# A change to a kernel

A Trainium2 kernel in raw Bass. Each change is traced through the code before it is run; then its result is given, and at the end why.

## The inputs

From the reference program:

~~~python
D_MODEL = 1024
BATCH = 1
SEQ = 512
DEPTH = 2
DEC_BATCH = 1
DEC_SEQ = 32
PAST_LEN = 1024
CHUNK = 64
N_A_LAYERS = DEPTH // 2
N_B_LAYERS = DEPTH - N_A_LAYERS
POOL_WINDOWS = (2, 4, 8, 16)
N_POOL_GROUPS = len(POOL_WINDOWS)
POOL_GROUP_DIM = D_MODEL // N_POOL_GROUPS
POOL_BUF = max(POOL_WINDOWS) - 1
N_HEADS = 16
HEAD_DIM = D_MODEL // N_HEADS
KV_WIDTH = N_HEADS * HEAD_DIM
ATTN_SCALE = HEAD_DIM ** -0.5
QBLOCK = 128
FORGET_BIAS = 2.0
N_EXPERTS = 16
N_EXPERT_GROUPS = 4
EXPERTS_PER_GROUP = N_EXPERTS // N_EXPERT_GROUPS
TOP_K = 2
D_EXPERT = D_MODEL // 2
EPS = 1e-6
NEG_INF = -1e30
kernel_name = 'yoco_pool_fox_moe_stream_step'
_drawn_inputs = setup_inputs
def setup_inputs(seed: int = 0) -> dict:
    key = jax.random.key(seed)
    ks = jax.random.split(key, 32)
    def nrm(k, shape, s):
        return s * jax.random.normal(k, shape, jnp.float32)
    return {
        'x_prompt': nrm(ks[0], (BATCH, SEQ, D_MODEL), 1.0),
        'x_sample': nrm(ks[1], (DEC_BATCH, DEC_SEQ, D_MODEL), 1.0),
        'cache_pool': nrm(ks[2], (N_A_LAYERS, DEC_BATCH, POOL_BUF, D_MODEL), 1.0),
        'cache_k': nrm(ks[3], (DEC_BATCH, PAST_LEN, N_HEADS, HEAD_DIM), 1.0),
        'cache_v': nrm(ks[4], (DEC_BATCH, PAST_LEN, N_HEADS, HEAD_DIM), 1.0),
        'cache_logf': jax.nn.log_sigmoid(FORGET_BIAS + nrm(ks[5], (DEC_BATCH, PAST_LEN, N_HEADS), 0.5)),
        'c_prompt': nrm(ks[6], (BATCH, D_MODEL), 1.0),
        'c_sample': nrm(ks[7], (DEC_BATCH, D_MODEL), 1.0),
        'ada_w': nrm(ks[8], (DEPTH, D_MODEL, 6 * D_MODEL), 0.5 * D_MODEL ** -0.5),
        'ada_b': nrm(ks[9], (DEPTH, 6 * D_MODEL), 0.02),
        'norm_g': 1.0 + nrm(ks[10], (DEPTH, 2, D_MODEL), 0.02),
        'w_pool': nrm(ks[11], (N_A_LAYERS, N_POOL_GROUPS, POOL_GROUP_DIM, POOL_GROUP_DIM), POOL_GROUP_DIM ** -0.5),
        'pool_scale': 1.0 + nrm(ks[12], (N_A_LAYERS, D_MODEL), 0.1),
        'kv_ada_w': nrm(ks[13], (D_MODEL, 2 * D_MODEL), 0.5 * D_MODEL ** -0.5),
        'kv_ada_b': nrm(ks[14], (2 * D_MODEL,), 0.02),
        'kv_norm': 1.0 + nrm(ks[15], (D_MODEL,), 0.02),
        'w_kvf': nrm(ks[16], (D_MODEL, 2 * KV_WIDTH + N_HEADS), D_MODEL ** -0.5),
        'b_f': FORGET_BIAS + nrm(ks[17], (N_HEADS,), 0.5),
        'k_norm': 1.0 + nrm(ks[18], (HEAD_DIM,), 0.02),
        'w_q': nrm(ks[19], (N_B_LAYERS, D_MODEL, KV_WIDTH), D_MODEL ** -0.5),
        'q_norm': 1.0 + nrm(ks[20], (N_B_LAYERS, HEAD_DIM), 0.02),
        'w_o': nrm(ks[21], (N_B_LAYERS, KV_WIDTH, D_MODEL), KV_WIDTH ** -0.5),
        'w_router': nrm(ks[22], (D_MODEL, N_EXPERTS), D_MODEL ** -0.5),
        'b_router': nrm(ks[23], (N_EXPERTS,), 0.01),
        'w_gate': nrm(ks[24], (DEPTH, N_EXPERTS, D_MODEL, D_EXPERT), D_MODEL ** -0.5),
        'w_up': nrm(ks[25], (DEPTH, N_EXPERTS, D_MODEL, D_EXPERT), D_MODEL ** -0.5),
        'w_down': nrm(ks[26], (DEPTH, N_EXPERTS, D_EXPERT, D_MODEL), D_EXPERT ** -0.5),
    }
def setup_inputs(seed=0):
    import zlib
    import numpy as np
    out = dict(_drawn_inputs(seed))
    spreads = {}
    factors = {'cache_logf': 8.0, 'k_norm': 2.834, 'q_norm': 8.0}
    for name, (base, spread) in spreads.items():
        noise = np.random.default_rng([zlib.crc32(name.encode()), seed]).standard_normal(out[name].shape)
        drawn = base * np.exp(spread * noise) if base else spread * noise
        out[name] = jnp.asarray(drawn.astype(out[name].dtype))
    for name, factor in factors.items():
        out[name] = (out[name] * factor).astype(out[name].dtype)
    return out
~~~

## The kernel

This version passes the check below. Parts that the changes do not touch are left out, as marked.

~~~python
import concourse.bass as bass
from concourse import mybir
from contextlib import ExitStack
def bass_yoco_stream_step(
    nc, x_prompt, x_sample, cache_pool, cache_k, cache_v, cache_logf, c_prompt, c_sample,
    ada_w, ada_b, norm_g, w_pool, pool_scale, kv_ada_w, kv_ada_b, kv_norm, w_kvf, b_f,
    k_norm, w_q, q_norm, w_o, w_router, b_router, w_gate, w_up, w_down,
    y_prompt, y_sample, pool_prompt, k_prompt, v_prompt, logf_prompt,
    pool_sample, k_sample, v_sample, logf_sample,
):
    fp32, bf16, i32 = mybir.dt.float32, mybir.dt.bfloat16, mybir.dt.int32
    ALU, ACT, AX = mybir.AluOpType, mybir.ActivationFunctionType, mybir.AxisListType
    P = 128
    D = x_prompt.shape[2]
    SEQ, DEC = x_prompt.shape[1], x_sample.shape[1]
    PAST = cache_k.shape[1]
    NH, HD = cache_k.shape[2], cache_k.shape[3]
    NE = w_router.shape[1]
# ... lines 19 to 24 left out
    EPS, NEG = 1e-6, -1e30
    KC = D // P
    KE = DE // P
    TP = SEQ // P
    TS = TP
    NT = TP + 1
    TOK = SEQ + DEC
    NPAIR = NH // 2
    CT = PAST // P
    NF = TP + CT + 1
    SCALE = HD ** -0.5
    rows = [P] * TP + [DEC]
    col = [t * P for t in range(NT)]
    NASSIGN = 2 * TOK
    NOV = NASSIGN // P
    XROWS = NASSIGN + P
    YROWS = NE * P + NOV * P
    ada_d = nc.dram_tensor("ada_d", (2, 14 * D), fp32, kind="Internal").ap()
    xs_d = nc.dram_tensor("xs_d", (XROWS, D), fp32, kind="Internal").ap()
    ys_d = nc.dram_tensor("ys_d", (YROWS, D), fp32, kind="Internal").ap()
    f_d = nc.dram_tensor("f_d", (NF * NH, P), fp32, kind="Internal").ap()
# ... lines 46 to 54 left out
    proj_src = ([kvf_v[:, :, 512 * c:512 * (c + 1)] for c in range(4)]
# ... lines 56 to 60 left out
    G_SLOT, U_SLOT, D_SLOT = 0, 2, 4
    NPE = NE // 2
# ... lines 63 to 69 stand in the diff
        def sb(name, shape, dt=fp32):
            return ctx.enter_context(nc.sbuf_tensor(name, shape, dt))
        def sem(name):
            return ctx.enter_context(nc.semaphore(name))
        x = sb("x", [P, NT, D])
        h = sb("h", [P, NT, D])
        hT_raw = sb("hT_raw", [P, KC * TOK])
        ring = sb("ring", [P, 6, 4096])
        mod = sb("mod", [P, 3, 2, D])
        gainb = sb("gainb", [P, D])
        hT = hT_raw[:, :].rearrange("p (k t) -> p k t", k=KC)
        partT = hT_raw[:, 0:TOK]
# ... lines 82 to 85 left out
        hf = h[:, :, :].rearrange("p t d -> p (t d)")
# ... lines 87 to 92 left out
        rf = ring[:, :, :].rearrange("p s n -> p (s n)")
        kk = rf[:, 8192:8192 + NT * D].rearrange("p (t d) -> p t d", t=NT)
# ... lines 95 to 115 stand in the diff
        smask = sb("smask", [P, DEC])
# ... lines 117 to 124 left out
        cs = sb("cs", [P, 2, KC])
# ... lines 126 to 128 left out
        eps = sb("eps", [P, 1])
# ... lines 130 to 132 left out
        knb = sb("knb", [P, HD])
        qnb = sb("qnb", [P, HD])
# ... lines 135 to 174 left out
        ss = bandf[:, 1024:1024 + NT * NH].rearrange("p (t n) -> p t n", t=NT)
# ... lines 176 to 179 left out
        pb = [ctx.enter_context(nc.psum_tensor(f"pb{i}", [P, 512], fp32)) for i in range(8)]
# ... lines 181 to 185 left out
        slot_loaded = [sem(f"slot{i}_loaded") for i in range(6)]
        unit_used = sem("unit_used")
# ... lines 188 to 193 stand in the diff
        bias_loaded = [sem(f"adab{i}_loaded") for i in range(2)]
        ada_staged = sem("ada_staged")
        ada_stored = [sem(f"ada{i}_stored") for i in range(7)]
        ab_loaded = sem("ab_loaded")
        a_ready = sem("a_ready")
        g_loaded = sem("g_loaded")
# ... lines 200 to 206 stand in the diff
        root_ready = sem("root_ready")
# ... lines 208 to 214 left out
        tr_act = sem("tr_act")
        tr_dve = sem("tr_dve")
        logits_done = sem("logits_done")
# ... lines 218 to 232 left out
        proj_done = sem("proj_done")
        proj_act = sem("proj_act")
        proj_dve = sem("proj_dve")
        f_done = sem("f_done")
        part_done = sem("part_done")
        part_copied = sem("part_copied")
# ... lines 239 to 249 left out
        nfb_loaded = sem("nfb_loaded")
        kv_out = sem("kv_out")
        qk_ss = sem("qk_ss")
        qk_root = sem("qk_root")
        qk_ready = sem("qk_ready")
# ... lines 255 to 304 left out
        def bc(ap, n, axis):
            a = ap.unsqueeze(axis)
            shape = list(a.shape)
            shape[axis] = n
            return a.to_broadcast(shape)
        block = ctx.enter_context(nc.Block())
        STAGES = [(0, 1, norm_g[0, 0]), (3, 4, norm_g[0, 1]), (6, 7, kv_norm), (8, 9, norm_g[1, 0]),
# ... lines 312 to 317 left out
        def _(sp):
            def load(slot, src):
                dst = ring[:, slot, :]
                if len(src.shape) == 3:
                    dst = dst.rearrange("p (k n) -> p k n", k=src.shape[1])
                sp.dma_start(dst, src).then_inc(slot_loaded[slot], 16)
# ... lines 324 to 336 left out
            def experts(layer):
# ... lines 338 to 341 left out
                def first(kind, e):
                    view, slot = {"g": (wg_v, G_SLOT + e), "u": (wu_v, U_SLOT + e), "d": (wd_v, D_SLOT + e)}[kind]
# ... lines 344 to 350 stand in the diff
                    load(slot, w(view, e))
                def turn(e, par):
                    sp.wait_ge(E.gate, e + (e0 - 1))
                    load(G_SLOT + par, w(wg_v, e))
                    sp.wait_ge(E.down, 2 * e + (2 * e0 - 4))
# ... lines 356 to 362 stand in the diff
                    first(kind, int(e))
# ... lines 364 to 392 left out
            sp.wait_ge(proj_dve, 2 * NT)
            sp.dma_start(v_prompt[0].rearrange("(t p) h d -> p t (h d)", p=P), vv[:, 0:TP, :]).then_inc(kv_out, 16)
            sp.dma_start(v_sample[0].rearrange("p h d -> p (h d)"), vv[0:DEC, TS, :]).then_inc(kv_out, 16)
            sp.wait_ge(lf_ready, 1)
            sp.dma_start(logf_prompt[0].rearrange("(t p) h -> p t h", p=P), LF[:, 0:TP, :]).then_inc(kv_out, 16)
            sp.dma_start(logf_sample[0], LF[0:DEC, NF - 1, :]).then_inc(kv_out, 16)
            sp.wait_ge(qk_ready, NT)
            sp.dma_start(k_prompt[0].rearrange("(t p) h d -> p t (h d)", p=P), kk[:, 0:TP, :]).then_inc(kv_out, 16)
# ... lines 401 to 407 stand in the diff
                dst = y_prompt[0, t * P:(t + 1) * P, :] if t < TP else y_sample[0]
                sp.dma_start(dst, x[0:rows[t], t, :]).then_inc(out_stored, 16)
            sp.wait_ge(kv_out, 16 * 6)
# ... lines 411 to 413 left out
        def _(pool):
            g = nc.gpsimd
            count = [0]
            def link(ins):
                count[0] += 1
                ins.then_inc(chain_p, 1)
                pool.wait_ge(chain_p, count[0])
# ... lines 421 to 458 left out
            def load_ab(m):
                shift, scale, gain = STAGES[m]
# ... lines 461 to 472 left out
            def load_g(i):
# ... lines 474 to 477 left out
                g.dma_start(mod[:, 2, 0, :], ada_d[0:1, v * D:(v + 1) * D].to_broadcast([P, D])).then_inc(g_loaded, 16)
                g.dma_start(mod[0:DEC, 2, 1, :], ada_d[1:2, v * D:(v + 1) * D].to_broadcast([DEC, D])).then_inc(g_loaded, 16)
            load_ab(0)
            load_g(0)
            pool.wait_ge(a_ready, 1)
# ... lines 483 to 495 stand in the diff
                            out=xs_d[:, :], out_offset=bass.IndirectOffsetOnAxis(ap=posi[0:rows[t], 0, r, t:t + 1], axis=0),
                            in_=h[0:rows[t], t, :], in_offset=None).then_inc(scattered, 16)
# ... lines 498 to 507 left out
                def step(e, par, more):
# ... lines 509 to 514 left out
                    dst = ys_d[row:row + P, :] if isinstance(e, int) else ys_d[bass.ds(row, P), :]
                    g.dma_start(dst, ysb[:, par, :]).then_inc(y_stored[par], 16)
# ... lines 517 to 527 stand in the diff
                        g.dma_start(xg[:, 0, :], xs_d[bass.ds(off, P), :]).then_inc(ov_x[layer], 16)
                        pool.wait_ge(ov_act[layer], 4 * j + 4)
                        pool.wait_ge(ov_dve[layer], 3 * j + 3)
                        g.dma_start(ys_d[bass.ds(j * P + NE * P, P), :], ysb[:, 0, :]).then_inc(ov_y[layer], 16)
                        pool.wait_ge(ov_y[layer], 16 * j + 16)
                for t in range(NT):
                    for r in range(2):
                        g.indirect_dma_start(
                            out=yg[0:rows[t], t, r, :], out_offset=None, in_=ys_d[:, :],
                            in_offset=bass.IndirectOffsetOnAxis(ap=posi[0:rows[t], 1, r, t:t + 1], axis=0),
                        ).then_inc(yg_loaded[t], 16)
# ... lines 539 to 549 stand in the diff
            for gi in range(4):
                if gi == 1:
                    pool.wait_ge(at_o, TP * NH)
# ... lines 553 to 556 left out
                g.dma_start(cv[b], cvv[gi]).then_inc(sa_loaded[b], 16)
                for j in range(4):
                    src = fv[gi, j, TP:NF, :].unsqueeze(0)
# ... lines 560 to 567 left out
        def _(pe):
            T = nc.tensor
            def ada(grp, units=range(4)):
                bank = pb[grp % 2]
                if grp >= 2 and units[0] == 0:
                    pe.wait_ge(ada_staged, grp - 1)
                for u in units:
                    n = 4 * grp + u
                    pe.wait_ge(slot_loaded[ada_slot[n]], 16 * (n // 6 + 1))
                    w = ring[:, ada_slot[n], :].rearrange("p (k j n) -> p k j n", k=2, j=4)
                    for k in range(2):
                        for j in range(4):
                            last = T.matmul(bank[32 * j:32 * j + 32, :], cT[:, 2 * u + k, :], w[:, k, j, :],
                                            start=(u == 0 and k == 0), stop=(u == 3 and k == 1),
                                            tile_position=(0, 32 * j))
                    last.then_inc(unit_used, 1)
            def transposes(src, idx, srcready, half_cols, tiles=range(NT)):
                for t in tiles:
                    srcready(t)
                    for b in range(2):
                        s = idx * NT + t
                        if s:
                            pe.wait_ge((tr_act, tr_dve)[b], s)
                        for c in range(4):
                            last = T.transpose(pb[2 + b][:, c * P:c * P + rows[t]], half_cols(src, t, 4 * b + c),
                                               ident[0:rows[t], 0:rows[t]])
                        last.then_inc(tr_done, 1)
            def by_stride(src, t, k):
                return src[0:rows[t], t, k:D:KC]
            def by_chunk(src, t, k):
# ... lines 598 to 604 stand in the diff
                            k = j * KC // 4 + i
                            last = T.matmul(bank[32 * j:32 * j + 32, 0:n], wrf[:, k, :, :].rearrange("p a e -> p (a e)"),
                                            hT[:, k, c0:c0 + n], start=(i == 0), stop=(i == KC // 4 - 1),
                                            tile_position=(0, 32 * j))
# ... lines 609 to 615 stand in the diff
                for t in range(NT) if layer == 0 else range(TP - 1, NT):
                    h_transposed(6 * layer, 4 * layer or 1, t)
# ... lines 618 to 624 stand in the diff
                T.matmul(pb[6][:, 128:128 + NT * NE], tri_s[:, :], m, start=True, stop=True)
                T.matmul(pb[7][:, 128:128 + NT * NE], ones[:, :], m, start=True, stop=True).then_inc(rank_done, 1)
            def pe_tx(S, i, b, par):
                for half, done in enumerate((S.xt_act, S.xt_dve)):
                    if not (isinstance(i, int) and i + b == 0):
                        pe.wait_ge(done, i + b)
# ... lines 631 to 751 left out
            for t in range(NT):
# ... lines 753 to 755 left out
                for b in range(2):
# ... lines 757 to 763 left out
                                            start=(k == 0), stop=(k == 1))
# ... lines 765 to 816 stand in the diff
            with pe.Fori(0, NPAIR) as j:
# ... lines 818 to 831 left out
                def turn(n):
# ... lines 833 to 858 left out
            with pe.Fori(0, 2) as gp:
                for par in range(2):
# ... lines 861 to 880 left out
                    T.transpose(pb[2][0:DEC, 0:P], Ss[:, PAST:SK], ident[:, :]).then_inc(sa_t, 1)
# ... lines 882 to 887 left out
            transposes(oo, 5, lambda t: None, by_stride)
# ... lines 889 to 902 stand in the diff
            route(1)
            ranks(1)
            experts(1)
        @block.scalar
        def _(act):
# ... lines 908 to 917 left out
            def load_bias(grp):
                src = (ada_b[0], grp * 2048) if grp < 3 else (kv_ada_b, 0) if grp == 3 else (ada_b[1], (grp - 4) * 2048)
                if grp >= 2:
                    act.wait_ge(ada_staged, grp - 1)
                for s in range(2):
                    A.dma_start(adab[s:P:32, grp % 2, :],
                                src[0][src[1]:src[1] + 2048].rearrange("(j n) -> j n", j=4)).then_inc(bias_loaded[grp % 2], 16)
            def store_ada(grp):
                act.wait_ge(ada_staged, grp + 1)
                for s in range(2):
                    A.dma_start(ada_d[s, grp * 2048:(grp + 1) * 2048].rearrange("(j n) -> j n", j=4),
                                stage[s:P:32, grp % 2, :]).then_inc(ada_stored[grp], 16)
# ... lines 930 to 940 left out
            def copy_transposed(idx, dst, tiles=range(NT)):
                for t in tiles:
                    act.wait_ge(tr_done, 2 * (idx * NT + t) + 1)
                    A.activation(dst[:, 0:4, col[t]:col[t] + rows[t]],
                                 pb[2][:, :].rearrange("p (c t) -> p c t", c=4)[:, :, 0:rows[t]],
                                 ACT.Copy).then_inc(tr_act, 1)
# ... lines 947 to 963 left out
            for t in range(NT):
                for b in range(2):
# ... lines 966 to 968 left out
                    A.activation(diffT[:, 4 * b:4 * b + 4, 0:rows[t]],
                                 pb[2 + b][:, :].rearrange("p (c t) -> p c t", c=4)[:, :, 0:rows[t]],
                                 ACT.Copy).then_inc(mix_diffT, 1)
                if t:
                    root_of_mixed(t - 1)
# ... lines 974 to 988 stand in the diff
                e0 = layer * NE
                def copy_x(S, i, b, par, with_wait=True):
# ... lines 991 to 993 left out
                    A.activation(xgT[:, par, 0:4, :], pb[0][:, :].rearrange("p (c t) -> p c t", c=4),
                                 ACT.Copy).then_inc(S.xt_act, 1)
# ... lines 996 to 1036 left out
                for t in range(NT):
                    act.wait_ge(yg_loaded[t], 32 * (layer + 1))
                    A.activation(yg[0:rows[t], t, 0, :], yg[0:rows[t], t, 0, :], ACT.Copy,
                                 scale=wts[0:rows[t], 0, t:t + 1]).then_inc(yg_scaled, 1)
                    if layer == 0:
                        if t >= 2:
                            copy_transposed(1, hT, [t - 2])
                        if t:
# ... lines 1045 to 1050 stand in the diff
            act.wait_ge(combined, NT)
            square_root(3, TS)
            copy_transposed(1, hT, [TP - 1])
            def copy_proj(c, dst):
                u, t = divmod(c, NT)
                act.wait_ge(proj_done, c + 1)
                if t < TP:
                    last = A.activation(dst[u // 2][:, t, 512 * (u % 2):512 * (u % 2) + 512], pb[4 + c % 2][:, :], ACT.Copy)
                else:
                    for j in range(4):
# ... lines 1061 to 1103 stand in the diff
                    A.activation(nfh[:, s, :], nfb[:, bass.ds(2 * j + s, 1), :, :].rearrange("p o t k -> p (o t k)"),
                                 ACT.Copy).then_inc(at_nf, 1)
# ... lines 1106 to 1110 left out
                def out(n):
# ... lines 1112 to 1114 left out
                    A.activation(oo[:, b, bass.ds(j * 2 * HD + s * HD, HD)], pb[6 + n % 2][:, 0:HD], ACT.Copy,
                                 scale=rs[:, n, 1:2]).then_inc(at_o, 1)
# ... lines 1117 to 1151 left out
        def _(dve):
            V = nc.vector
            n_chain = [0]
            def link(ins):
                n_chain[0] += 1
                ins.then_inc(chain_v, 1)
                dve.wait_ge(chain_v, n_chain[0])
# ... lines 1159 to 1165 left out
            def stage_ada(grp):
                if grp >= 2:
                    dve.wait_ge(ada_stored[grp - 2], 32)
                dve.wait_ge(bias_loaded[grp % 2], 32 * (grp // 2 + 1))
                dve.wait_ge(unit_used, 4 * (grp + 1))
                V.tensor_tensor(stage[:, grp % 2, :], pb[grp % 2][:, :], adab[:, grp % 2, :], ALU.add).then_inc(ada_staged, 1)
# ... lines 1172 to 1190 left out
            def norm_tile(m, n_root, t):
                r, s = rows[t], t // TP
                if n_root:
                    dve.wait_ge(root_ready, NT * (n_root - 1) + t + 1)
                    link(V.reciprocal(rstd[0:r, t:t + 1], rstd[0:r, t:t + 1]))
                V.scalar_tensor_tensor(out=h[0:r, t, :], in0=x[0:r, t, :], scalar=rstd[0:r, t:t + 1],
                                       in1=mod[0:r, 0, s, :], op0=ALU.mult, op1=ALU.mult).then_inc(norm_mul, 1)
                dve.wait_ge(norm_mul, NT * m + t + 1)
                V.tensor_tensor(h[0:r, t, :], h[0:r, t, :], mod[0:r, 1, s, :], ALU.add).then_inc(h_ready, 1)
            def copy_transposed(idx, dst, tiles=range(NT)):
                for t in tiles:
                    dve.wait_ge(tr_done, 2 * (idx * NT + t) + 2)
                    V.tensor_copy(dst[:, 4:8, col[t]:col[t] + rows[t]],
                                  pb[3][:, :].rearrange("p (c t) -> p c t", c=4)[:, :, 0:rows[t]]).then_inc(tr_dve, 1)
# ... lines 1205 to 1227 left out
            V.memset(t5[:, 1, :], 0.0).then_inc(g_free, 1)
# ... lines 1229 to 1235 stand in the diff
                link(V.tensor_reduce(out, a, axis=AX.X, op=op))
# ... lines 1237 to 1333 left out
            def experts(layer):
# ... lines 1335 to 1379 left out
                for t in range(NT):
# ... lines 1381 to 1387 left out
                    if layer == 0 and t >= 2:
                        copy_transposed(1, hT, [t - 2])
# ... lines 1390 to 1397 stand in the diff
            V.memset(t5[:, 1, :], 0.0).then_inc(g_free, 1)
            norm_tile(2, 3, TS)
            copy_transposed(1, hT, [TP - 1])
            def copy_proj(c):
                u, t = divmod(c, NT)
                dve.wait_ge(proj_done, c + 1)
                dst = (kk, vv, qq)[u // 2]
                if t < TP:
                    last = V.tensor_copy(dst[:, t, 512 * (u % 2):512 * (u % 2) + 512], pb[4 + c % 2][:, :])
                else:
                    for j in range(4):
# ... lines 1409 to 1434 stand in the diff
            V.tensor_tensor(z[:, 0:TP, :], zp[:, 0:TP, :], bc(bfb[:, :], TP, 1), ALU.add)
            link(V.tensor_tensor(z[0:DEC, TS, :], zp[0:DEC, TS, :], bfb[0:DEC, :], ALU.add))
            V.scalar_tensor_tensor(out=za[:, :, :], in0=z[:, :, :], scalar=-1.0, in1=z[:, :, :],
                                   op0=ALU.mult, op1=ALU.max).then_inc(f_abs, 1)
# ... lines 1439 to 1442 left out
            V.scalar_tensor_tensor(out=LF[0:DEC, NF - 1, :], in0=z[0:DEC, TS, :], scalar=0.0, in1=za[0:DEC, TS, :],
# ... lines 1444 to 1459 stand in the diff
                tt(tF[:, t, :], tF[:, t, :], tF[:, t - 1, :], ALU.add)
# ... lines 1461 to 1463 left out
            link(V.tensor_copy(Fs[:, 0, :], c6[:, 0, :]))
# ... lines 1465 to 1473 stand in the diff
            dve.wait_ge(tr_act, NT * 5)
# ... lines 1475 to 1579 left out
def kernel(**inputs):
# ... lines 1581 to 1591 left out
    B, S, D = shape['x_prompt']
    BD, SD, _ = shape['x_sample']
    LA, _, PB, _ = shape['cache_pool']
    H, HD = shape['cache_k'][2:]
# ... lines 1596 to 1602 left out
~~~

## The check

Each version is built for the chip and then run in the instruction-level simulator with its race detector on. The run must end, and the outputs must be finite and agree with the reference within bounds. A version can fail by a data race, a semaphore race, a deadlock, NaN or inf, wrong values, a read of memory that it has not written, or a refusal by the build. The simulator fills memory that was never written with NaN and refuses most reads of bytes that still belong to an earlier tile.

## Change 1, to the kernel above

~~~diff
--- before.py
+++ after.py
@@ -63,7 +63,7 @@
     ada_slot = [n % 6 for n in range(NADA)]
     before0 = [ada_slot.count(s) for s in range(6)]
     before_proj = [n + NPE for n in before0]
-    before1 = [n + (3, 3, 1, 1, 0, 0)[s] for s, n in enumerate(before_proj)]
+    before1 = [n + (4, 4, 0, 0, 0, 0)[s] for s, n in enumerate(before_proj)]
     MOE_BEFORE = [before0, before1]
     ctx = ExitStack()
     with ctx:
@@ -95,21 +95,22 @@
         qq = rf[:, 13312:13312 + NT * D].rearrange("p (t d) -> p t d", t=NT)
         vv = rf[:, 18432:18432 + NT * D].rearrange("p (t d) -> p t d", t=NT)
         yg = rf[:, 8192:8192 + NT * 2 * D].rearrange("p (t r n) -> p t r n", t=NT, r=2)
-        kT = hT
-        qT = hf[:, 0:KC * TOK].rearrange("p (k t) -> p k t", k=KC)
-        nfb = rf[:, 8192:8192 + NH * SEQ].rearrange("p (h t k) -> p h t k", h=NH, t=TP)
-        oo = rf[:, 0:NT * D].rearrange("p (t d) -> p t d", t=NT)
-        qz = rf[:, 5120:5120 + 2 * SEQ].rearrange("p (s t) -> p s t", s=2)
-        S_sb = rf[:, 6144:8192].rearrange("p (b n) -> p b n", b=4)
+        kT = hf[:, 0:KC * TOK].rearrange("p (k t) -> p k t", k=KC)
+        qT = hT
+        nfb = rf[:, 0:NH * SEQ].rearrange("p (h t k) -> p h t k", h=NH, t=TP)
+        oo = rf[:, 8192:8192 + NT * D].rearrange("p (t d) -> p t d", t=NT)
+        qz = rf[:, 13312:13312 + 2 * SEQ].rearrange("p (s t) -> p s t", s=2)
+        S_sb = rf[:, 14336:16384].rearrange("p (b n) -> p b n", b=4)
+        partT_f = rf[:, 13312:13312 + TOK]
         mf = mod[:, :, :, :].rearrange("p a s d -> p (a s d)")
         PT = rf[:, 23552:24576].rearrange("p (b n) -> p b n", b=2)
         ck = [v.rearrange("p (t n) -> p t n", t=CT) for v in (mf[:, 0:2048], rf[:, 16384:18432])]
-        cv = [v.rearrange("p (t n) -> p t n", t=CT) for v in (mf[:, 2048:4096], hf[:, 0:2048])]
-        bias_s = [mf[:, 4096:4096 + (CT + 1) * P], hf[:, 2048:2048 + (CT + 1) * P]]
-        kTc = [rf[:, 23552:24576], rf[:, 5120:6144]]
+        cv = [v.rearrange("p (t n) -> p t n", t=CT) for v in (mf[:, 2048:4096], hT_raw[:, 0:2048])]
+        bias_s = [mf[:, 4096:4096 + (CT + 1) * P], hT_raw[:, 2048:2048 + (CT + 1) * P]]
+        kTc = [rf[:, 23552:24576], rf[:, 13312:14336]]
         SK = PAST + DEC
-        Ss = rf[:, 6144:6144 + SK]
-        PTs = hf[:, 3200:3200 + (CT + 1) * P].rearrange("p (t n) -> p t n", t=CT + 1)
+        Ss = rf[:, 14336:14336 + SK]
+        PTs = hT_raw[:, 3200:3200 + (CT + 1) * P].rearrange("p (t n) -> p t n", t=CT + 1)
         ident = sb("ident", [P, P])
         identb = sb("identb", [P, P], bf16)
         causal = sb("causal", [P, P], bf16)
@@ -188,6 +189,7 @@
         x_loaded = sem("x_loaded")
         small_loaded = sem("small_loaded")
         tail_stored = sem("tail_stored")
+        rows_filled = sem("rows_filled")
         c_loaded = sem("c_loaded")
         c_silu = sem("c_silu")
         c_ready = sem("c_ready")
@@ -200,7 +202,6 @@
         gp_ready = sem("gp_ready")
         adab_zero = sem("adab_zero")
         qk_sq = sem("qk_sq")
-        qk_ms = sem("qk_ms")
         at_nf = sem("at_nf")
         g_free = sem("g_free")
         squares = sem("squares")
@@ -344,7 +345,7 @@
                     if layer == 0:
                         last = max(n for n in range(NADA) if ada_slot[n] == slot)
                         sp.wait_ge(unit_used, last + 1)
-                    elif kind == "u":
+                    elif kind == "g":
                         sp.wait_ge(o_done, 2 * NT)
                     else:
                         sp.wait_ge(tr_done, 2 * NT * 6)
@@ -356,7 +357,7 @@
                     load(D_SLOT + 1 - par, w(wd_v, e - 1))
                     sp.wait_ge(E.up, e + (e0 - 1))
                     load(U_SLOT + par, w(wu_v, e))
-                order = ["g0", "u0", "g1", "d0", "u1"] if layer == 0 else ["g0", "d0", "g1", "u0", "u1"]
+                order = ["g0", "u0", "g1", "d0", "u1"] if layer == 0 else ["u0", "d0", "u1", "g0", "g1"]
                 for n, (kind, e) in enumerate(order):
                     if layer == 0 and n == 2:
                         sp.wait_ge(xg_loaded[1], 16)
@@ -401,7 +402,7 @@
             sp.dma_start(k_sample[0].rearrange("p h d -> p (h d)"), kk[0:DEC, TS, :]).then_inc(kv_out, 16)
             sp.wait_ge(at_o, TP * NH)
             for n in range(6, 8):
-                load(2 + n % 2, proj_src[n])
+                load(n % 2, proj_src[n])
             experts(1)
             for t in range(NT):
                 sp.wait_ge(combined, NT + t + 1)
@@ -483,13 +484,10 @@
             g.dma_start(gainb[:, :], pool_scale[0:1, :].to_broadcast([P, D])).then_inc(g_loaded, 16)
             load_ab(1)
             g.dma_start(xs_d[NASSIGN:XROWS, :], x_prompt[0, 0:P, :]).then_inc(tail_stored, 16)
-            for j in range(0, NOV, TP):
-                n = min(TP, NOV - j) * P
-                g.dma_start(ys_d[(NE + j) * P:(NE + j) * P + n, :], x_prompt[0, 0:n, :]).then_inc(tail_stored, 16)
             load_g(1)
             def dispatch(layer):
                 pool.wait_ge(pos_ready, layer + 1)
-                pool.wait_ge(tail_stored, 16 * (1 + (NOV + TP - 1) // TP))
+                pool.wait_ge(tail_stored, 16)
                 for t in range(NT):
                     for r in range(2):
                         g.indirect_dma_start(
@@ -517,11 +515,16 @@
                 with pool.Fori(0, NE // 2 - 1) as i:
                     for par in range(2):
                         step(2 * i + par, par, True)
+                if layer == 0:
+                    for j in range(0, NOV, TP):
+                        n = min(TP, NOV - j) * P
+                        g.dma_start(ys_d[(NE + j) * P:(NE + j) * P + n, :], x_prompt[0, 0:n, :]).then_inc(rows_filled, 16)
                 step(NE - 2, 0, False)
                 step(NE - 1, 1, False)
                 n_ov = pool.value_load(tabi[0:1, NE + 2 * NOV:NE + 2 * NOV + 1], min_val=0, max_val=NOV)
                 for par in range(2):
                     pool.wait_ge(y_stored[par], 16 * (NE // 2) * (layer + 1))
+                pool.wait_ge(rows_filled, 16 * ((NOV + TP - 1) // TP))
                 with pool.If(n_ov > 0):
                     with pool.Fori(0, n_ov) as j:
                         off = pool.value_load(tabi[0:1, bass.ds(NE + NOV + j, 1)], min_val=0, max_val=NASSIGN)
@@ -539,11 +542,13 @@
             dispatch(0)
             load_ab(3)
             pool.wait_ge(f_stored, 32)
+            for half in range(2):
+                pool.wait_ge(proj_done, NT * (5 + half))
+                for t in range(TP):
+                    h0, n = half * NH // 2, NH // 2
+                    src = f_d[t * NH + h0:t * NH + h0 + n, :].unsqueeze(0).to_broadcast([P, n, P])
+                    g.dma_start(nfb[:, h0:h0 + n, t, :], src).then_inc(nfb_loaded, 16)
             pool.wait_ge(tr_done, 2 * NT * 5)
-            pool.wait_ge(kv_out, 16 * 6)
-            for t in range(TP):
-                src = f_d[t * NH:(t + 1) * NH, :].unsqueeze(0).to_broadcast([P, NH, P])
-                g.dma_start(nfb[:, :, t, :], src).then_inc(nfb_loaded, 16)
             ckv = cache_k[0].rearrange("(t p) (g h) d -> g p t (h d)", p=P, g=4)
             cvv = cache_v[0].rearrange("(t p) (g h) d -> g p t (h d)", p=P, g=4)
             fv = f_d.rearrange("(i g j) k -> g j i k", g=4, j=4)
@@ -598,7 +603,7 @@
                 return src[0:rows[t], t, k * P:(k + 1) * P]
             def h_transposed(idx, stage_no, t):
                 transposes(h, idx, lambda t: pe.wait_ge(h_ready, NORM_DONE[stage_no] - NT + t + 1), by_stride, [t])
-            def narrow_product(turn, banks, which, done):
+            def narrow_product(turn, banks, which, part, done):
                 for bank, c0, n in ((pb[banks[0]], 0, SEQ), (pb[banks[1]], SEQ, DEC)):
                     for i in range(KC // 4):
                         for j in range(4):
@@ -609,7 +614,7 @@
                 last.then_inc(part_done, 1)
                 pe.wait_ge(part_copied, 2 * turn)
                 for t in range(NT):
-                    last = T.matmul(pb[6][0:rows[t], t * NE:(t + 1) * NE], partT[:, col[t]:col[t] + rows[t]],
+                    last = T.matmul(pb[6][0:rows[t], t * NE:(t + 1) * NE], part[:, col[t]:col[t] + rows[t]],
                                     sel[:, which, :], start=True, stop=True)
                 last.then_inc(done, 1)
             def route(layer):
@@ -618,7 +623,7 @@
                 s = 6 * layer * NT
                 pe.wait_ge(tr_act, s + NT)
                 pe.wait_ge(tr_dve, s + NT)
-                narrow_product((1, 3)[layer], (4, 5), 0, logits_done)
+                narrow_product((1, 3)[layer], (4, 5), 0, partT, logits_done)
             def ranks(layer):
                 pe.wait_ge(pick_ready, layer + 1)
                 m = Mb[:, :, :].rearrange("p t e -> p (t e)")
@@ -765,52 +770,66 @@
                     last.then_inc(mix_y, 1)
                 if t < 4:
                     ada(3, [t])
-            ada(4)
             route(0)
+            ada(4, [0, 1])
+            ranks(0)
+            ada(4, [2, 3])
             ada(5)
-            ranks(0)
             ada(6)
             pe.wait_ge(ada_staged, 7)
             experts(0)
-            def project(u0, n_units, ready_pass, stage_no, fpart):
-                h_transposed(ready_pass, stage_no, 0)
-                c = u0 * NT
-                for u in range(u0, u0 + n_units):
+            def project(c):
+                u, t = divmod(c, NT)
+                w = ring[:, u % 2, :]
+                if t == 0:
                     pe.wait_ge(slot_loaded[u % 2], 16 * (before_proj[u % 2] + u // 2 + 1))
-                    w = ring[:, u % 2, :]
-                    for t in range(NT):
-                        if u == u0:
-                            if t + 1 < NT:
-                                h_transposed(ready_pass, stage_no, t + 1)
-                            pe.wait_ge(tr_act, ready_pass * NT + t + 1)
-                            pe.wait_ge(tr_dve, ready_pass * NT + t + 1)
-                        if c >= 2:
-                            pe.wait_ge((proj_act, proj_dve)[c % 2], c // 2)
-                        for k in range(KC):
-                            if t < TP:
-                                last = T.matmul(pb[4 + c % 2][:, :], hT[:, k, col[t]:col[t] + P],
-                                                w[:, k * 512:(k + 1) * 512], start=(k == 0), stop=(k == KC - 1))
-                                continue
-                            for j in range(4):
-                                last = T.matmul(pb[4 + c % 2][32 * j:32 * j + DEC, 0:P], hT[:, k, SEQ:TOK],
-                                                w[:, k * 512 + j * P:k * 512 + (j + 1) * P],
-                                                start=(k == 0), stop=(k == KC - 1), tile_position=(0, 32 * j))
-                        last.then_inc(proj_done, 1)
-                        c += 1
-                if fpart:
-                    narrow_product(2, (0, 1), 1, f_done)
-            project(0, 4, 1, 2, True)
-            project(4, 2, 2, 3, False)
+                if u in (0, 4):
+                    turn = (1 if u == 0 else 2) * NT + t + 1
+                    pe.wait_ge(tr_act, turn)
+                    pe.wait_ge(tr_dve, turn)
+                if c >= 2:
+                    pe.wait_ge((proj_act, proj_dve)[c % 2], c // 2)
+                for k in range(KC):
+                    if t < TP:
+                        last = T.matmul(pb[4 + c % 2][:, :], hT[:, k, col[t]:col[t] + P],
+                                        w[:, k * 512:(k + 1) * 512], start=(k == 0), stop=(k == KC - 1))
+                        continue
+                    for j in range(4):
+                        last = T.matmul(pb[4 + c % 2][32 * j:32 * j + DEC, 0:P], hT[:, k, SEQ:TOK],
+                                        w[:, k * 512 + j * P:k * 512 + (j + 1) * P],
+                                        start=(k == 0), stop=(k == KC - 1), tile_position=(0, 32 * j))
+                last.then_inc(proj_done, 1)
+            h_transposed(1, 2, 0)
+            for t in range(NT):
+                if t + 1 < NT:
+                    h_transposed(1, 2, t + 1)
+                project(t)
+            narrow_product(2, (0, 1), 1, partT_f, f_done)
+            for c in range(NT, 2 * NT):
+                project(c)
             pe.wait_ge(lf_ready, 1)
             lf = LF[:, :, :].rearrange("p t n -> p (t n)")
             T.matmul(pb[6][:, 0:NF * NH], tri_i[:, :], lf, start=True, stop=True)
             T.matmul(pb[7][:, 0:NF * NH], ones[:, :], lf, start=True, stop=True).then_inc(csum_done, 1)
+            for c in range(2 * NT, 3 * NT):
+                project(c)
             pe.wait_ge(F_ready, 1)
             ff = Fs[:, :, :].rearrange("p t n -> p (t n)")
             T.transpose(pb[0][:, 0:P], ff[:, 0:P], ident[:, :])
             T.transpose(pb[0][0:NF * NH - P, P:2 * P], ff[:, P:NF * NH], ident[:, :]).then_inc(fT_done, 1)
-            transposes(kk, 3, lambda t: pe.wait_ge(qk_ready, t + 1), by_chunk)
-            transposes(qq, 4, lambda t: pe.wait_ge(qk_ready, NT + t + 1), by_chunk)
+            for t in range(NT):
+                project(3 * NT + t)
+                if t:
+                    h_transposed(2, 3, t - 1)
+            h_transposed(2, 3, TS)
+            for t in range(NT):
+                project(4 * NT + t)
+                transposes(kk, 3, lambda t: pe.wait_ge(qk_ready, t + 1), by_chunk, [t])
+            for t in range(NT):
+                project(5 * NT + t)
+                if t:
+                    transposes(qq, 4, lambda t: pe.wait_ge(qk_ready, NT + t + 1), by_chunk, [t - 1])
+            transposes(qq, 4, lambda t: pe.wait_ge(qk_ready, NT + t + 1), by_chunk, [TS])
             pe.wait_ge(tr_act, 5 * NT)
             pe.wait_ge(tr_dve, 5 * NT)
             NB = 2 * TP
@@ -889,14 +908,14 @@
             pe.wait_ge(tr_act, 6 * NT)
             pe.wait_ge(tr_dve, 6 * NT)
             for u in range(2):
-                pe.wait_ge(slot_loaded[2 + u], 16 * (before_proj[2 + u] + 1))
+                pe.wait_ge(slot_loaded[u], 16 * (before_proj[u] + 4))
             for c in range(2 * NT):
                 t, u = divmod(c, 2)
                 if c >= 2:
                     pe.wait_ge(o_added, c - 1)
                 for k in range(KC):
                     last = T.matmul(pb[4 + u][0:rows[t], :], hT[:, k, col[t]:col[t] + rows[t]],
-                                    ring[:, 2 + u, k * 512:(k + 1) * 512], start=(k == 0), stop=(k == KC - 1))
+                                    ring[:, u, k * 512:(k + 1) * 512], start=(k == 0), stop=(k == KC - 1))
                 last.then_inc(o_done, 1)
                 if u and t >= 2:
                     h_transposed(6, 4, t - 2)
@@ -974,15 +993,13 @@
             root_of_mixed(TS)
             store_ada(3)
             load_bias(5)
-            store_ada(4)
-            load_bias(6)
-            def copy_partials(turn, banks):
+            def copy_partials(turn, banks, part):
                 act.wait_ge(part_done, turn)
-                A.activation(partT[:, 0:SEQ], pb[banks[0]][:, :], ACT.Copy).then_inc(part_copied, 1)
-                A.activation(partT[:, SEQ:TOK], pb[banks[1]][:, 0:DEC], ACT.Copy).then_inc(part_copied, 1)
+                A.activation(part[:, 0:SEQ], pb[banks[0]][:, :], ACT.Copy).then_inc(part_copied, 1)
+                A.activation(part[:, SEQ:TOK], pb[banks[1]][:, 0:DEC], ACT.Copy).then_inc(part_copied, 1)
             def route(layer):
                 copy_transposed(6 * layer, hT, (range(NT), range(TP - 1, NT))[layer])
-                copy_partials((1, 3)[layer], (4, 5))
+                copy_partials((1, 3)[layer], (4, 5), partT)
                 act.wait_ge(l_ready, layer + 1)
                 A.activation(sc[:, :, :], L[:, :, :], ACT.Exp).then_inc(exp_ready, 1)
             def experts(layer):
@@ -1045,6 +1062,8 @@
                             act.wait_ge(combined, t)
                             square_root(3, t - 1)
             route(0)
+            store_ada(4)
+            load_bias(6)
             store_ada(5)
             store_ada(6)
             experts(0)
@@ -1061,43 +1080,73 @@
                         c0 = 512 * (u % 2) + j * P
                         last = A.activation(dst[u // 2][0:DEC, t, c0:c0 + P], pb[4 + c % 2][32 * j:32 * j + DEC, 0:P], ACT.Copy)
                 last.then_inc(proj_act, 1)
-            def squares_of(src, n0):
-                for t in range(NT):
-                    if n0 + t >= 2:
-                        act.wait_ge(qk_ss, n0 + t - 1)
-                    A.activation(mod[0:rows[t], 2, (n0 + t) % 2, :], src[0:rows[t], t, :], ACT.Square).then_inc(qk_sq, 1)
-            def root(n):
-                act.wait_ge(qk_ms, n)
-                A.activation(ss[:, :, :], ss[:, :, :], ACT.Sqrt).then_inc(qk_root, 1)
-            for c in range(0, 4 * NT, 2):
-                copy_proj(c, (kk, vv, qq))
-                if c == 0:
-                    copy_transposed(1, hT, [TS])
-            copy_partials(2, (0, 1))
+            def head_root(src, n, t, others):
+                r = rows[t]
+                act.wait_ge(proj_dve, others)
+                if n >= 2:
+                    act.wait_ge(qk_ss, n - 1)
+                A.activation(mod[0:r, 2, n % 2, :], src[0:r, t, :], ACT.Square).then_inc(qk_sq, 1)
+                act.wait_ge(qk_ss, n + 1)
+                A.activation(ss[0:r, t, :], ss[0:r, t, :], ACT.Sqrt, scale=1.0 / HD, bias=eps[0:r, :]).then_inc(qk_root, 1)
+            def k_root(t):
+                head_root(kk, t, t, NT)
+            def q_root(t):
+                head_root(qq, NT + t, t, (5 * NT + t + 1) // 2)
+            def proj(*cs):
+                for c in cs:
+                    copy_proj(c, (kk, vv, qq))
+            def th(*tiles):
+                copy_transposed(2, hT, tiles)
+            def tk(*tiles):
+                copy_transposed(3, kT, tiles)
+            def tq(*tiles):
+                copy_transposed(4, qT, tiles)
+            proj(0)
+            copy_transposed(1, hT, [TS])
+            proj(2, 4)
+            copy_partials(2, (0, 1), partT_f)
             act.wait_ge(f_abs, 1)
             A.activation(za[:, :, :], za[:, :, :], ACT.Exp, scale=-1.0).then_inc(f_exp, 1)
             act.wait_ge(f_1p, 1)
             A.activation(za[:, :, :], za[:, :, :], ACT.Ln).then_inc(f_ln, 1)
-            copy_transposed(2, hT, range(TP))
-            copy_proj(4 * NT, (kk, vv, qq))
-            copy_transposed(2, hT, [TS])
-            act.wait_ge(proj_dve, 2 * NT)
-            squares_of(kk, 0)
-            root(1)
-            for c in range(4 * NT + 2, 6 * NT, 2):
-                copy_proj(c, (kk, vv, qq))
-            act.wait_ge(proj_dve, 3 * NT)
+            proj(6, 8)
+            k_root(0)
+            proj(10)
+            k_root(1)
+            proj(12)
+            k_root(2)
+            proj(14)
+            k_root(3)
             act.wait_ge(fT_done, 1)
             A.activation(fT[:, 0, :], pb[0][:, 0:P], ACT.Copy, scale=-1.0).then_inc(fT_ready, 1)
             A.activation(fT[0:NF * NH - P, 1, :], pb[0][0:NF * NH - P, P:2 * P], ACT.Copy, scale=-1.0).then_inc(fT_ready, 1)
             act.wait_ge(fT_ready, 2)
             A.dma_start(f_d[0:P, :], fT[:, 0, :]).then_inc(f_stored, 16)
             A.dma_start(f_d[P:NF * NH, :], fT[0:NF * NH - P, 1, :]).then_inc(f_stored, 16)
-            squares_of(qq, NT)
-            root(2)
-            copy_transposed(3, kT)
-            copy_transposed(4, qT)
-            act.wait_ge(nfb_loaded, 16 * TP)
+            k_root(4)
+            proj(16)
+            th(0, 1)
+            proj(18)
+            th(2, 3, 4)
+            proj(20)
+            tk(0, 1)
+            proj(22)
+            tk(2, 3)
+            proj(24)
+            tk(4)
+            q_root(0)
+            proj(26)
+            tq(0)
+            q_root(1)
+            tq(1)
+            q_root(2)
+            proj(28)
+            tq(2)
+            q_root(3)
+            q_root(4)
+            tq(3, 4)
+            act.wait_ge(kv_out, 16 * 6)
+            act.wait_ge(nfb_loaded, 2 * 16 * TP)
             NB = 2 * TP
             with act.Fori(0, NPAIR) as j:
                 for s in range(2):
@@ -1229,7 +1278,6 @@
             stage_ada(3)
             for t in range(TP - 1, NT):
                 norm_tile(1, 2, t)
-            stage_ada(4)
             def tt(out, a, b, op):
                 link(V.tensor_tensor(out, a, b, op))
             def red(out, a, op=ALU.max):
@@ -1390,8 +1438,9 @@
                     if layer == 0 and t:
                         norm_tile(2, 3, t - 1)
             pick(0)
+            places(0)
+            stage_ada(4)
             stage_ada(5)
-            places(0)
             stage_ada(6)
             experts(0)
             link(V.memset(t5[:, 0, :], 0.0))
@@ -1409,26 +1458,32 @@
                         c0 = 512 * (u % 2) + j * P
                         last = V.tensor_copy(dst[0:DEC, t, c0:c0 + P], pb[4 + c % 2][32 * j:32 * j + DEC, 0:P])
                 last.then_inc(proj_dve, 1)
-            def head_norm(src, gain, n0):
-                for t in range(NT):
-                    r = rows[t]
-                    dve.wait_ge(qk_sq, n0 + t + 1)
-                    V.tensor_reduce(ss[0:r, t, :], mod[0:r, 2, (n0 + t) % 2, :].rearrange("p (h d) -> p h d", h=NH),
-                                    axis=AX.X, op=ALU.add).then_inc(qk_ss, 1)
-                dve.wait_ge(qk_ss, n0 + NT)
-                V.tensor_scalar(ss[:, :, :], ss[:, :, :], 1.0 / HD, EPS, ALU.mult, ALU.add).then_inc(qk_ms, 1)
-                dve.wait_ge(qk_root, n0 // NT + 1)
-                link(V.reciprocal(ss[:, :, :], ss[:, :, :]))
-                for t in range(NT):
-                    r = rows[t]
-                    v = src[0:r, t, :].rearrange("p (h d) -> p h d", h=NH)
-                    link(V.tensor_tensor(v, v, bc(ss[0:r, t, :], HD, 2), ALU.mult))
-                    V.tensor_tensor(v, v, bc(gain[0:r, :], NH, 1), ALU.mult).then_inc(qk_ready, 1)
-            for c in range(1, 4 * NT, 2):
-                copy_proj(c)
-                if c == 1:
-                    copy_transposed(1, hT, [TS])
-            link(V.memset(ss[:, :, :], float(HD)))
+            def head_norm(src, gain, n, t):
+                r = rows[t]
+                dve.wait_ge(qk_sq, n + 1)
+                V.tensor_reduce(ss[0:r, t, :], mod[0:r, 2, n % 2, :].rearrange("p (h d) -> p h d", h=NH),
+                                axis=AX.X, op=ALU.add).then_inc(qk_ss, 1)
+                dve.wait_ge(qk_root, n + 1)
+                link(V.reciprocal(ss[0:r, t, :], ss[0:r, t, :]))
+                v = src[0:r, t, :].rearrange("p (h d) -> p h d", h=NH)
+                link(V.tensor_tensor(v, v, bc(ss[0:r, t, :], HD, 2), ALU.mult))
+                V.tensor_tensor(v, v, bc(gain[0:r, :], NH, 1), ALU.mult).then_inc(qk_ready, 1)
+            def proj(*cs):
+                for c in cs:
+                    copy_proj(c)
+            def k_norm(t):
+                head_norm(kk, knb, t, t)
+            def q_norm(t):
+                head_norm(qq, qnb, NT + t, t)
+            def th(*tiles):
+                copy_transposed(2, hT, tiles)
+            def tk(*tiles):
+                copy_transposed(3, kT, tiles)
+            def tq(*tiles):
+                copy_transposed(4, qT, tiles)
+            proj(1)
+            copy_transposed(1, hT, [TS])
+            proj(3)
             link(V.memset(z[:, :, :], 0.0))
             dve.wait_ge(f_done, 1)
             zp = pb[6][:, 0:NT * NH].rearrange("p (t e) -> p t e", t=NT)
@@ -1444,16 +1499,15 @@
                                    op0=ALU.min, op1=ALU.subtract)
             V.scalar_tensor_tensor(out=LF[:, 0:TP, :], in0=z[:, 0:TP, :], scalar=0.0, in1=za[:, 0:TP, :],
                                    op0=ALU.min, op1=ALU.subtract).then_inc(lf_ready, 1)
+            proj(5)
             scale_ready(3)
-            for t in range(NT):
-                norm_tile(3, 0, t)
-                if t:
-                    copy_transposed(2, hT, [t - 1])
-            copy_proj(4 * NT + 1)
-            copy_transposed(2, hT, [TS])
-            head_norm(kk, knb, 0)
-            for c in range(4 * NT + 3, 6 * NT, 2):
-                copy_proj(c)
+            norm_tile(3, 0, 0)
+            proj(7)
+            norm_tile(3, 0, 1)
+            norm_tile(3, 0, 2)
+            proj(9)
+            norm_tile(3, 0, 3)
+            norm_tile(3, 0, 4)
             dve.wait_ge(csum_done, 1)
             link(V.tensor_copy(tF[:, :, :], pb[7][:, 0:NF * NH].rearrange("p (t n) -> p t n", t=NF)))
             for t in range(1, TP - 1):
@@ -1465,9 +1519,36 @@
             link(V.tensor_copy(Fs[:, TP, :], c6[:, TP, :]))
             tt(Fs[:, 1:TP, :], c6[:, 1:TP, :], tF[:, 0:TP - 1, :], ALU.add)
             V.tensor_tensor(Fs[:, TP + 1:NF, :], c6[:, TP + 1:NF, :], tF[:, TP:NF - 1, :], ALU.add).then_inc(F_ready, 1)
-            head_norm(qq, qnb, NT)
-            copy_transposed(3, kT)
-            copy_transposed(4, qT)
+            k_norm(0)
+            k_norm(1)
+            proj(11)
+            k_norm(2)
+            proj(13)
+            k_norm(3)
+            k_norm(4)
+            proj(15)
+            th(0)
+            proj(17)
+            th(1, 2)
+            proj(19)
+            th(3, 4)
+            tk(0)
+            proj(21)
+            tk(1, 2)
+            proj(23)
+            tk(3, 4)
+            proj(25)
+            q_norm(0)
+            tq(0)
+            q_norm(1)
+            proj(27)
+            tq(1)
+            q_norm(2)
+            tq(2)
+            q_norm(3)
+            proj(29)
+            q_norm(4)
+            tq(3, 4)
             dve.wait_ge(ada_stored[6], 32)
             link(V.memset(qz, 0.0))
             link(V.memset(qbd[:, :, :, :], 0.0))
~~~

### Trace

1. Hunks in order.
- `before1` becomes +4 on slots 0 and 1.
- `kT` moves to `hf` and `qT` to `hT`. `nfb` moves to rf 0:8192, `oo` to 8192:13312, `qz` and `partT_f` to 13312, `S_sb`/`Ss` to 14336, and `cv[1]`, `bias_s[1]`, `PTs` to `hT_raw`.
- `rows_filled` is new and `qk_ms` is gone.
- Layer 1 expert loads are reordered, and the output weights use slots 0 and 1.
- The `ys_d` fill moves into dispatch. The `nfb` loads go by halves.
- `narrow_product` takes `part`. `ada(4)` and `stage_ada(4)` move.
- `project` goes per c, interleaved with transposes.
- ACT and DVE get per-tile head norms and interleaved copies.

2. Slot counts. Units 0, 2, 4 load slot 0 and 1, 3, 5 load slot 1; one output unit follows on each, giving 4. PE waits `16 * (before_proj[u] + 4)`. Layer 1 starts from +4 on those slots and +0 on slots 2 to 5. The counts agree.

3. Is `nfb` loaded over live weights? Half 0 is heads 0..7, rf 0:4096, slot 0, last used by unit 4. The wait is `proj_done` 25. Half 1 is slot 1 with `proj_done` 30. ACT waits 2*16*4 = 128, matching eight DMAs. The output weights reuse the slots after `at_o` 64, which follows ACT's `nfb` reads. Closed.

4. Does `oo` land on unsaved `kk`? ACT now waits `kv_out` 96 (six DMAs) before the attention loop, and `tr_done` past pass 3 covers PE's reads. `qz` is cleared by DVE after `tq(3, 4)`, which waits `tr_done` 50, so `qq` has been read. Layer 1 "u" and "d" loads wait `tr_done` 60, after the `oo` transposes; "g" waits `o_done` 10. Closed.

5. Does `hT` get overwritten under a projection? Pass 2 tile t-1 is transposed after project(15+t); unit 3 of tile t-1 is c = 14+t, earlier on PE. For pass 4, transposes of tile t-1 follow project(25+t), while its last reader is c = 24+t. The Trainium skill's tensor-engine page says matmuls complete in program order, so `tr_done` covers those reads. `kT` on `h` is written only after pass 3 `tr_done`, which follows every pass 2 read. Closed.

6. `norm_tile(3, 0, 0)` overwrites `h` after `proj(5)`, so `proj_done` is at least 6, past all of pass 1. `partT_f` (13312:13856) lies in `yg`/`qq`: it is written after `combined` 5, and `qq` is first written at c = 20, after `f_done`. Closed.

7. `rows_filled`: two DMAs give 32, and the wait is 16*((8+3)//4) = 32. The rows start at NE*P, apart from the expert rows. In layer 1 the wait is already met. `ada(4)` uses pb[0] while ranks use pb[6] and pb[7]; PE's ada(6) waits `ada_staged` 5, which DVE gives after `places(0)` and rank completion. No cycle.

8. Deadlock trace, early. c=7 needs `proj_dve` 3, which is `proj(5)`, after `lf_ready`; ACT's Exp and Ln follow `copy_partials`, which PE fed. c=12 needs `proj_act` 6, c=10, after k_root(0); that needs DVE's k_norm(0), after csum, issued after c=9. fT needs `F_ready`, given before k_norm(0). It advances.

9. Deadlock trace, late. Transposing qq tile 0 needs `qk_ready` 6; q_root(0) needs `proj_dve` (25+0+1)//2 = 13, which is c=25. PE then runs project(27), for which `proj_dve` 13 is enough. Tile 2 needs q_norm(2), with q_root(2) waiting 14, c=27. The last tile waits 15, c=29. All counts are reachable.

10. Is `kk` complete at each Square? DVE's part is covered by `proj_dve` 5. ACT's own copies are c = 0, 2, 4, 6, 8. Tile 3's copy is c=8; PE's project(10) waits `proj_act` 5 and ACT's proj(10) waits `proj_done` 11 before `k_root(3)`. Tile 1's copy is c=6, confirmed by c=8's wait. Semaphores order the k side.

11. The same question for `qq`. ACT copies c = 20 (tile 0), 22 (2), 24 (4), 26 (1), 28 (3). ACT issues `proj(26)`, `tq(0)`, `q_root(1)`. Square in `q_root(1)` reads `src[0:r, t, :]`, tile 1, including the 512 columns that c=26 just wrote. Its waits are `proj_dve` (25+1+1)//2 = 13 and `qk_ss` n-1 = 5. Neither depends on `proj_act` 14.

12. Does `tq(0)` close it? It waits `tr_done` 41. PE gives that after project(26), which waited `proj_act` 13, c=24; its transposes wait `tr_act` 20 and `qk_ready` 6. The first wait on `proj_act` 14 is project(28), later. So nothing proves c=26's copy complete before Square reads it; only ACT queue order stands there, with one ACT instruction between.

13. Tile 3 repeats it: `proj(28)`, `tq(2)`, `q_root(3)`. `tr_done` 45 follows project(28), which waited only `proj_act` 14. The waits are `proj_dve` 14 and `qk_ss` 7. The removed order had `act.wait_ge(fT_ready, 2)`, on later ACT instructions, between c=28 and `squares_of(qq, NT)`; fT now comes before the q copies.

14. The Trainium skill's VectorE page says a same-engine read after write is not made safe by issue order, that a ScalarE accumulator case was read stale too, and that one intervening operation removed the measured symptom. An intervening instruction may thus save the values on silicon, yet a detector that follows semaphores has no edge. DVE code uses `link` for the same dependence.

15. Other DVE reads: q_norm(t) rewrites `qq` after `qk_sq`, whose Square waited the matching `proj_dve`. `ss` is written per row range before Sqrt, so the dropped memset leaves no unwritten read; aliases of `bandf` stand in omitted lines.

16. Counts, slots and space reuse hold. The exposed place is ACT reading its own c=26 and c=28 copies without a semaphore. The forecast is a data race there, tempered by the possibility that in-order ACT with an intervening operation is accepted.

Verdict before the run: it fails with a data race (chance of passing: 50 in 100).

### Result

The version failed with a data race.

~~~text
RaceCondition: Single-core race (core 0)
READ(ring) without proper synchronization with prior op WRITE(ring) which is Activation instruction #215, but this READ is only synchronized with Activation instructions through #214.
Prior Instruction I-4126 : ACT Activation wait:S[proj_done]>=27 out=[dt.float32@ring_set+14848:[[24576, 128], [1, 512]]] in=[dt.float32@pb4_set:[[512, 128], [1, 512]], 0, 1, 0] func=ActivationFunctionType.Copy  update:S[proj_act]++1
Current Instruction I-4131 : ACT Activation wait:S[qk_ss]>=5 out=[dt.float32@mod_set+4096:[[6144, 128], [1, 1024]]] in=[dt.float32@ring_set+14336:[[24576, 128], [1, 1024]], 0, 1, 0] func=ActivationFunctionType.Square  update:S[qk_sq]++1
~~~

## Trying a fix

Step 11 found this: I-4126 is c=26, waiting `proj_done` 27; I-4131 is `q_root(1)`'s Square, waiting `qk_ss` 5. Step 13 gives the twin, c=28 under `q_root(3)`. `q_root` must wait for ACT's own `proj_act`; step 10 shows `k_root` already ordered.

~~~diff
--- before.py
+++ after.py
@@ -1092,4 +1092,5 @@
                 head_root(kk, t, t, NT)
             def q_root(t):
+                act.wait_ge(proj_act, (5 * NT + t) // 2 + 1)
                 head_root(qq, NT + t, t, (5 * NT + t + 1) // 2)
             def proj(*cs):
~~~

The counts become 13, 14, 14, 15, 15 for tiles 0 to 4. Copy c=26 gives `proj_act` 14 and c=28 gives 15, so both exposed reads are ordered. ACT issues each counted copy before the wait, and those copies wait on nothing later, so no cycle appears. The remaining risk is a later fault in attention, where reused ring space meets left-out lines. Chance of passing: 74 in 100.

The patched version passed the check.

The run confirms that the added `proj_act` wait clears the reported race and that nothing else fails the check; the patched version was not run on a chip. The patch cures the fault for tiles 1 and 3. At tile 0 it asks for 13, the copy c=24, where c=20 needs only 11, so it gives up a little freedom there. The rest of the change stays, and the printed k side needs no mend.

## Why change 1 failed

The rule that decides: a read on ACT counts as ordered after an ACT write only through an explicit drain of ACT between them, or through a completion, the write's own or a later ACT compute instruction's, that a wait ahead of the read has observed, directly or through other engines; issue order on the queue supplies none. Before the change, `act.wait_ge(fT_ready, 2)` stood after the last q copy and before `squares_of(qq, NT)`, so the completion of later ACT instructions covered all the q copies.

Chip harm is unclear: the Trainium skill's VectorE page reports stale same-engine reads, including a ScalarE accumulator output used as `scale`, and one intervening DVE op that removed the DVE staleness. Here one ACT copy intervenes, which is not one of those measured cases.

The trace in hindsight. Steps 11 and 12 decided it, and both hold. The result settles the doubt in step 16, whether the check accepts ACT queue order with one operation between: it does not. The second place, in step 13, was not reached in the failing run; the patched version waits for `proj_act` 15 there and passed. Step 10's chain for the k side agrees with the code. The `bandf` aliases in step 15 rested on left-out lines.

To carry over. When per-tile reads are interleaved with the copies that fill those tiles on the same engine, find for each read an explicit drain of that engine between the tile's last copy and the read, or a wait ahead of the read that the completion of the tile's last copy on that engine, or of a later compute instruction there, must have fed, directly or through other engines. Do this especially where a wait that used to cover all tiles at once, such as the one on `fT_ready`, now stands ahead of the copies.
